# Depth of the raw weight staging pool in a two-layer macaron conv and stick-breaking attention kernel

A Trainium2 kernel in Tile, reviewed for correctness before it was run.

## The reference

~~~python
import math
import jax, jax.numpy as jnp
from jax import lax
import numpy as np
D_MODEL = 1024
BATCH = 1
SEQ = 256
DEPTH = 2
N_MIXERS = 2
N_CONV_LAYERS = (DEPTH + 1) // 2
N_ATTN_LAYERS = DEPTH // 2
D_FF = 2816
CONV_WIDTH = 31
N_HEADS = 16
HEAD_DIM = D_MODEL // N_HEADS
D_ATTN = N_HEADS * HEAD_DIM
BLOCK_Q = 128
RMS_EPS = 1e-6
LN_EPS = 1e-5
kernel_name = "macaron_conv_stickbreaking_hybrid"
def rms_norm(x, g):
    xf = x.astype(jnp.float32)
    y = xf * lax.rsqrt(jnp.mean(xf * xf, axis=-1, keepdims=True) + RMS_EPS)
    return (y * g.astype(jnp.float32)).astype(x.dtype)
def layer_norm(x, g, b):
    xf = x.astype(jnp.float32)
    mu = jnp.mean(xf, axis=-1, keepdims=True)
    var = jnp.mean(jnp.square(xf - mu), axis=-1, keepdims=True)
    y = (xf - mu) * lax.rsqrt(var + LN_EPS)
    return (y * g.astype(jnp.float32) + b.astype(jnp.float32)).astype(x.dtype)
def swiglu_ffn(h, w_in, w_out):
    gate, up = jnp.split(h @ w_in, 2, axis=-1)
    return (jax.nn.silu(gate) * up) @ w_out
def conformer_conv(h, w_pw1, b_pw1, w_dw, b_dw, ln_g, ln_b, w_pw2, b_pw2):
    val, gate = jnp.split(h @ w_pw1 + b_pw1, 2, axis=-1)
    u = val * jax.nn.sigmoid(gate)
    u = lax.conv_general_dilated(
        u, w_dw[:, None, :].astype(u.dtype),
        window_strides=(1,),
        padding=((CONV_WIDTH - 1, 0),),
        dimension_numbers=("NWC", "WIO", "NWC"),
        feature_group_count=D_MODEL,
    ) + b_dw
    u = jax.nn.silu(layer_norm(u, ln_g, ln_b))
    return u @ w_pw2 + b_pw2
def stick_breaking_attention(h, w_qkv, w_o):
    b, s, _ = h.shape
    qkv = (h @ w_qkv).reshape(b, s, 3, N_HEADS, HEAD_DIM)
    qkv = jnp.transpose(qkv, (2, 0, 3, 1, 4))
    q, k, v = qkv[0], qkv[1], qkv[2]
    n_blk = s // BLOCK_Q
    q_blocks = jnp.transpose(q.reshape(b, N_HEADS, n_blk, BLOCK_Q, HEAD_DIM), (2, 0, 1, 3, 4))
    starts = jnp.arange(n_blk, dtype=jnp.int32) * BLOCK_Q
    key_pos = jnp.arange(s, dtype=jnp.int32)
    scale = 1.0 / math.sqrt(HEAD_DIM)
    def one_block(args):
        qb, start = args
        z = jnp.einsum("bhqd,bhkd->bhqk", qb, k).astype(jnp.float32) * scale
        q_pos = start + jnp.arange(BLOCK_Q, dtype=jnp.int32)
        mask = key_pos[None, :] < q_pos[:, None]
        log_beta = jax.nn.log_sigmoid(z)
        log_1m = jnp.where(mask, log_beta - z, 0.0)
        suffix = lax.cumsum(log_1m, axis=3, reverse=True) - log_1m
        a = jnp.where(mask, jnp.exp(log_beta + suffix), 0.0)
        return jnp.einsum("bhqk,bhkd->bhqd", a.astype(v.dtype), v)
    out = lax.map(one_block, (q_blocks, starts))
    out = jnp.transpose(out, (1, 0, 3, 2, 4)).reshape(b, s, D_ATTN)
    return out @ w_o
def setup_inputs(seed: int = 0) -> dict:
    key = jax.random.key(seed)
    ks = jax.random.split(key, 16)
    f32 = jnp.float32
    nrm = lambda k, shape, scale: jax.random.normal(k, shape, f32) * scale
    return {
        "x": jax.random.normal(ks[0], (BATCH, SEQ, D_MODEL), f32),
        "norm_g": 1.0 + nrm(ks[1], (DEPTH, 3, D_MODEL), 0.01),
        "final_g": 1.0 + nrm(ks[2], (D_MODEL,), 0.01),
        "ffn_w_in": nrm(ks[3], (DEPTH, 2, D_MODEL, 2 * D_FF), D_MODEL ** -0.5),
        "ffn_w_out": nrm(ks[4], (DEPTH, 2, D_FF, D_MODEL), D_FF ** -0.5),
        "conv_w_pw1": nrm(ks[5], (N_CONV_LAYERS, D_MODEL, 2 * D_MODEL), D_MODEL ** -0.5),
        "conv_b_pw1": nrm(ks[6], (N_CONV_LAYERS, 2 * D_MODEL), 0.01),
        "conv_w_dw": nrm(ks[7], (N_CONV_LAYERS, CONV_WIDTH, D_MODEL), CONV_WIDTH ** -0.5),
        "conv_b_dw": nrm(ks[8], (N_CONV_LAYERS, D_MODEL), 0.01),
        "conv_ln_g": 1.0 + nrm(ks[9], (N_CONV_LAYERS, D_MODEL), 0.01),
        "conv_ln_b": nrm(ks[10], (N_CONV_LAYERS, D_MODEL), 0.01),
        "conv_w_pw2": nrm(ks[11], (N_CONV_LAYERS, D_MODEL, D_MODEL), D_MODEL ** -0.5),
        "conv_b_pw2": nrm(ks[12], (N_CONV_LAYERS, D_MODEL), 0.01),
        "attn_w_qkv": nrm(ks[13], (N_ATTN_LAYERS, D_MODEL, 3 * D_ATTN), D_MODEL ** -0.5),
        "attn_w_o": nrm(ks[14], (N_ATTN_LAYERS, D_ATTN, D_MODEL), D_ATTN ** -0.5),
    }
def reference(x, norm_g, final_g, ffn_w_in, ffn_w_out,
              conv_w_pw1, conv_b_pw1, conv_w_dw, conv_b_dw, conv_ln_g, conv_ln_b,
              conv_w_pw2, conv_b_pw2, attn_w_qkv, attn_w_o):
    for i in range(DEPTH):
        g = norm_g[i]
        x = x + 0.5 * swiglu_ffn(rms_norm(x, g[0]), ffn_w_in[i, 0], ffn_w_out[i, 0])
        h = rms_norm(x, g[1])
        j = i // N_MIXERS
        if i % N_MIXERS == 0:
            x = x + conformer_conv(h, conv_w_pw1[j], conv_b_pw1[j], conv_w_dw[j], conv_b_dw[j],
                                   conv_ln_g[j], conv_ln_b[j], conv_w_pw2[j], conv_b_pw2[j])
        else:
            x = x + stick_breaking_attention(h, attn_w_qkv[j], attn_w_o[j])
        x = x + 0.5 * swiglu_ffn(rms_norm(x, g[2]), ffn_w_in[i, 1], ffn_w_out[i, 1])
    return rms_norm(x, final_g)
_first_inputs = setup_inputs
def setup_inputs(seed=0):
    import zlib
    import numpy as np
    out = dict(_first_inputs(seed))
    spreads = {}
    factors = {'norm_g': 4.982,
     'final_g': 31.096,
     'conv_b_pw1': 8.0,
     'conv_b_dw': 14.248,
     'conv_ln_g': 38.644,
     'conv_ln_b': 40.73,
     'conv_b_pw2': 28.108}
    for name, (base, spread) in spreads.items():
        noise = np.random.default_rng([zlib.crc32(name.encode()), seed]).standard_normal(out[name].shape)
        drawn = base * np.exp(spread * noise) if base else spread * noise
        out[name] = __import__('jax').numpy.asarray(drawn.astype(out[name].dtype))
    for name, factor in factors.items():
        out[name] = (out[name] * factor).astype(out[name].dtype)
    return out
_narrow_inputs = setup_inputs
def setup_inputs(seed=0):
    out = dict(_narrow_inputs(seed))
    wider = {'final_g': 6.31, 'conv_ln_g': 5.26, 'conv_ln_b': 5.12, 'conv_b_pw2': 5.22}
    for name, times in wider.items():
        mean = out[name].mean()
        out[name] = (mean + times * (out[name] - mean)).astype(out[name].dtype)
    return out
_drawn_inputs = setup_inputs
def setup_inputs(seed=0):
    import zlib
    import numpy as np
    out = dict(_drawn_inputs(seed))
    spreads = {}
    factors = {}
    for name, (base, spread) in spreads.items():
        noise = np.random.default_rng([zlib.crc32(name.encode()), seed]).standard_normal(out[name].shape)
        drawn = base * np.exp(spread * noise) if base else spread * noise
        out[name] = __import__('jax').numpy.asarray(drawn.astype(out[name].dtype))
    for name, factor in factors.items():
        out[name] = (out[name] * factor).astype(out[name].dtype)
    return out
~~~

## The kernel before

This version passed the check below.

~~~python
from contextlib import ExitStack
import concourse.bass as bass
import concourse.tile as tile
from concourse import mybir
from concourse.masks import make_identity
from concourse._compat import with_exitstack
F32 = mybir.dt.float32
F32R = mybir.dt.float32r
BF16 = mybir.dt.bfloat16
AF = mybir.ActivationFunctionType
ALU = mybir.AluOpType
P = 128
D = 1024
KD = D // P
T = 2
DFF = 2816
NJ = DFF // 256
TAPS = 31
HEADS = 16
NPAIR = HEADS // 2
RMS_EPS = 1e-6
LN_EPS = 1e-5
NEG = -1.0e30
PAD = 224
@with_exitstack
def trunk_kernel(
    ctx: ExitStack,
    tc: tile.TileContext,
    x, norm_g, final_g, ffn_w_in, ffn_w_out,
    conv_w_pw1, conv_b_pw1, conv_w_dw, conv_b_dw, conv_ln_g, conv_ln_b,
    conv_w_pw2, conv_b_pw2, attn_w_qkv, attn_w_o,
    out,
):
    nc = tc.nc
    first_pool = ctx.enter_context(tc.tile_pool(name="first_pool", bufs=1))
    ring = ctx.enter_context(tc.tile_pool(name="ring", bufs=6))
    operands = ctx.enter_context(tc.tile_pool(name="operands", bufs=1))
    rawp = ctx.enter_context(tc.tile_pool(name="rawp", bufs=3))
    acts = ctx.enter_context(tc.tile_pool(name="acts", bufs=1))
    const = ctx.enter_context(tc.tile_pool(name="const", bufs=1))
    wk = ctx.enter_context(tc.tile_pool(name="wk", bufs=2))
    ps_u = ctx.enter_context(tc.tile_pool(name="ps_u", bufs=2, space=bass.MemoryType.PSUM))
    ps_t = ctx.enter_context(tc.tile_pool(name="ps_t", bufs=2, space=bass.MemoryType.PSUM))
    ps_v = ctx.enter_context(tc.tile_pool(name="ps_v", bufs=1, space=bass.MemoryType.PSUM))
    xt = [acts.tile([P, D], F32, name=f"x{t}") for t in range(T)]
    xv = x[0].rearrange("(t p) d -> t p d", p=P)
    ov = out[0].rearrange("(t p) d -> t p d", p=P)
    nc.gpsimd.memset(first_pool.tile([P, PAD], F32, name="pad"), 0.0)
    xT = operands.tile([P, T, KD, 2, P], F32R, name="xT")
    NG, NV = 48, 16 + 8
    grow = const.tile([NG, P], F32, name="grow")
    nc.scalar.dma_start(grow, norm_g.rearrange("i j (k p) -> (i j k) p", p=P))
    ident = const.tile([P, P], F32, name="ident")
    make_identity(nc, ident)
    vrow = const.tile([NV, P], F32, name="vrow")
    gvec = const.tile([P, NG], F32, name="gvec")
    vec = const.tile([P, NV], F32, name="vec")
    def load_rows_T(dst, src, n):
        ps = ps_t.tile([P, 512], F32, tag="tr", name="pst_vec")
        nc.tensor.transpose(ps[:, :n], src, ident[:n, :n])
        nc.vector.tensor_copy(dst, ps[:, :n])
    def load_vecs():
        r0 = 0
        for src in (
            conv_b_pw1.rearrange("i (k p) -> (i k) p", p=P),
            conv_b_dw.rearrange("i (k p) -> (i k) p", p=P),
        ):
            n = src.shape[0]
            load(vrow[r0 : r0 + n, :], src)
            r0 += n
        load_rows_T(vec, vrow, NV)
    B1, BD = 0, 16
    wd = const.tile([P, TAPS], F32, name="wd")
    wq = const.tile([P, 32, 8], F32, name="wq")
    ind = const.tile([P, 32], F32, name="ind")
    def load(dst, src):
        tc.keep_in_program_order(nc.sync.dma_start(dst, src))
    def load_conv_consts():
        load_vecs()
        nc.vector.tensor_reduce(
            ind, ident.rearrange("p (c i) -> p c i", i=4), axis=mybir.AxisListType.X, op=ALU.add
        )
        for dst, src in ((fg, conv_ln_g), (lnb, conv_ln_b)):
            load(dst, src[0:1, :].broadcast_to([P, D]))
        wrow = wk.tile([TAPS, P], F32, tag="sg", name="wrow")
        load(wrow, conv_w_dw[0, :, :P])
        ps = ps_t.tile([P, 512], F32, tag="tr", name="pst_wd")
        nc.tensor.transpose(ps[:, :TAPS], wrow, ident[:TAPS, :TAPS])
        nc.vector.tensor_copy(wd, ps[:, :TAPS])
        for b in range(2):
            rows = wk.tile([P, 4, 32], F32, tag="sg", name="rows")
            nc.gpsimd.memset(rows, 0.0)
            cols = slice(512 * b, 512 * b + 512)
            for m in range(8):
                i = 0 if m else 1
                load(
                    rows[16 * m : 16 * m + 16, i:, :],
                    conv_w_dw[0, 4 * m + i - 1 : 4 * m + 3, cols].rearrange("i (g c) -> g i c", c=32),
                )
            rowc = wk.tile([P, 32, 4], F32, tag="rowc", name="rowc")
            nc.gpsimd.tensor_copy(rowc, rows.rearrange("p i c -> p c i"))
            ps = ps_t.tile([P, 512], F32, tag="tr", name="pst_wq")
            nc.tensor.transpose(ps[:, :P], rowc.rearrange("p c i -> p (c i)"), ident)
            nc.vector.tensor_copy(
                wq[:, 16 * b : 16 * b + 16, :], ps[:, :P].rearrange("p (m g) -> p g m", g=16)
            )
    half = const.tile([P, 1], F32, name="half")
    nc.gpsimd.memset(half, -0.5)
    warm = const.tile([P, 1], F32, name="warm")
    nc.scalar.activation(warm, half, AF.Sigmoid)
    fg = const.tile([P, D], F32, name="fg")
    lnb = const.tile([P, D], F32, name="lnb")
    maskn = const.tile([P, P], BF16, name="maskn")
    identb = const.tile([P, P], BF16, name="identb")
    uid = [0]
    def nm(s):
        uid[0] += 1
        return f"{s}_{uid[0]}"
    def split(hi, lo, src, eng=None, copy=nc.scalar.copy):
        copy(hi, src)
        (eng or nc.vector).tensor_tensor(lo, src, hi.bitcast(F32), op=ALU.subtract)
    def load_w(src, shape, pieces=2):
        raw = rawp.tile([P, *shape], F32, tag="raw", name=nm("raw"))
        hi = ring.tile([P, *shape], F32R, tag="hi", name=nm("hi"))
        lo = ring.tile([P, *shape], F32R, tag="lo", name=nm("lo"))
        for c, s in enumerate(src):
            nc.sync.dma_start(raw[:, :, c, :], s)
        step = shape[0] // pieces
        for a in range(0, shape[0], step):
            ks = slice(a, a + step)
            split(hi[:, ks], lo[:, ks], raw[:, ks])
        return hi, lo
    def load_pairs(w, c0, c1, n, **kw):
        wv = w.rearrange("(k p) n -> p k n", p=P)
        return [
            load_w([wv[:, 4 * h : 4 * h + 4, c : c + n] for c in (c0, c1)], [4, 2, n], **kw) for h in range(2)
        ]
    def load_rows(w, k0, **kw):
        wv = w.rearrange("(k p) n -> p k n", p=P)
        hi, lo = load_w([wv[:, k0 : k0 + 2, :]], [2, 1, D], **kw)
        return hi[:, :, 0, :], lo[:, :, 0, :]
    def mm3(ps, lh, ll, rh, rl, start, stop):
        nc.tensor.matmul(ps, lh, rh, start=start, stop=False)
        nc.tensor.matmul(ps, lh, rl, start=False, stop=False)
        nc.tensor.matmul(ps, ll, rh, start=False, stop=stop)
    def rstd_of(ssum, scale, eps, name):
        v = wk.tile([P, 1], F32, tag="v1", bufs=4, name=nm("var"))
        nc.gpsimd.tensor_scalar(v, ssum, scale, eps, op0=ALU.mult, op1=ALU.add)
        r = wk.tile([P, 1], F32, tag=name, bufs=2, name=nm(name))
        nc.gpsimd.tensor_tensor(r, v, half, op=ALU.pow)
        return r
    def rms_stats(t):
        sq = wk.tile([P, D], F32, tag="sc4", name=nm("sq"))
        ss = wk.tile([P, 1], F32, tag="ss", bufs=4, name=nm("ss"))
        nc.scalar.activation(sq, xt[t], AF.Square, accum_out=ss)
        return rstd_of(ss, 1.0 / D, RMS_EPS, f"rstd{t}")
    def turn_x(t, q):
        ps = ps_t.tile([P, 4, P], F32, tag="tr", name=nm("ptr"))
        for i in range(4):
            k = 4 * q + i
            nc.tensor.transpose(ps[:, i, :], xt[t][:, k * P : (k + 1) * P], ident)
        return ps
    def gain(ps, gi, q):
        xg = wk.tile([P, 4, P], F32, tag="B", bufs=4, name=nm("xg"))
        g = gvec[:, gi * 8 + 4 * q : gi * 8 + 4 * q + 4]
        nc.vector.tensor_tensor(xg, ps, g.unsqueeze(2).broadcast_to([P, 4, P]), op=ALU.mult)
        return xg
    def operand(t):
        return xT[:, t, :, 0, :], xT[:, t, :, 1, :]
    def split_x(t, q, xg):
        h, l = operand(t)
        split(h[:, 4 * q : 4 * q + 4, :], l[:, 4 * q : 4 * q + 4, :], xg)
    def boundary(t, gi):
        for q in range(2):
            split_x(t, q, gain(turn_x(t, q), gi, q))
        return *operand(t), rms_stats(t)
    def u_step(ps, t, k, units):
        h, l = operand(t)
        wh, wl = units[k // 4]
        mm3(ps, h[:, k, :], l[:, k, :], wh[:, k % 4], wl[:, k % 4], k == 0, k == KD - 1)
    def u_mm(t, units, between=None):
        ps = ps_u.tile([P, 512], F32, tag="u", name=nm("psu"))
        for k in range(KD):
            u_step(ps, t, k, units)
            if between is not None and k == 2:
                between()
        return ps
    def u_cm(units):
        wts = [(h[:, k, :], l[:, k, :]) for h, l in units for k in range(h.shape[1])]
        ps = ps_u.tile([P, T, 2, P], F32, tag="u", name=nm("psc"))
        for k, (h, l) in enumerate(wts):
            last = k == KD - 1
            if not last:
                nc.tensor.matmul(ps, h, xT[:, :, k, :, :], start=k == 0, stop=False)
            nc.tensor.matmul(ps[:, :, 0, :], l, xT[:, :, k, 0, :], start=False, stop=False)
            if last:
                nc.tensor.matmul(ps, h, xT[:, :, k, :, :], start=False, stop=True)
        u = wk.tile([P, T, P], F32, tag="A", bufs=13, name=nm("u"))
        nc.scalar.copy(u, ps[:, :, 1, :])
        nc.vector.tensor_tensor(u, ps[:, :, 0, :], u, op=ALU.add)
        return u
    def row_rstd(hTs):
        pr = ps_t.tile([P, T, P], F32, tag="tr", name=nm("pr"))
        for t in range(T):
            rb = wk.tile([P, P], F32, tag="A", bufs=13, name=nm("rb"))
            nc.gpsimd.tensor_copy(rb, hTs[t][2].broadcast_to([P, P]))
            nc.tensor.transpose(pr[:, t, :], rb, ident)
        rrow = acts.tile([P, T, P], F32, tag="rrow", name=nm("rrow"))
        nc.vector.tensor_copy(rrow, pr)
        return rrow
    def ffn(i, f, gi, hTs, next_gi, first=None, start=None, hook=None, final=False):
        w_in, w_out = ffn_w_in[i, f], ffn_w_out[i, f]
        act, aT = {}, {}
        def gate(t, j, ps):
            rstd = hTs[t][2]
            s = wk.tile([P, 256], F32, tag="A", bufs=13, name=nm("s"))
            nc.scalar.activation(s, ps[:, 0:256], AF.Sigmoid, scale=rstd)
            p = wk.tile([P, 256], F32, tag="A", bufs=13, name=nm("p"))
            nc.vector.scalar_tensor_tensor(p, ps[:, 0:256], rstd, s, op0=ALU.mult, op1=ALU.mult)
            a = wk.tile([P, 256], F32, tag="A", bufs=13, name=nm("a"))
            nc.vector.scalar_tensor_tensor(a, ps[:, 256:512], rstd, p, op0=ALU.mult, op1=ALU.mult)
            act[t, j] = a
        def A(t, j):
            a = act.pop((t, j))
            pt = ps_t.tile([P, 2, P], F32, tag="tr", name=nm("ptr"))
            for q in range(2):
                nc.tensor.transpose(pt[:, q, :], a[:, q * P : (q + 1) * P], ident)
            ah = operands.tile([P, 2, P], F32R, tag="H", bufs=4, name=nm("ah"))
            al = operands.tile([P, 2, P], F32R, tag="L", bufs=4, name=nm("al"))
            split(ah, al, pt)
            aT[t, j] = [ah[:, q, :] for q in range(2)], [al[:, q, :] for q in range(2)]
        def C(j, units, rrow):
            hs, ls = [], []
            for q in range(2):
                for c in range(2):
                    u = u_cm([w[:, :, c, q * P : (q + 1) * P] for w in unit] for unit in units)
                    if c == 0:
                        nc.vector.tensor_tensor(u, u, rrow, op=ALU.mult)
                        a = wk.tile([P, T, P], F32, tag="A", bufs=13, name=nm("s"))
                        nc.scalar.activation(a, u, AF.Sigmoid)
                        nc.vector.tensor_tensor(a, a, u, op=ALU.mult)
                        nc.gpsimd.tensor_tensor(a, a, rrow, op=ALU.mult)
                    else:
                        nc.vector.tensor_tensor(a, a, u, op=ALU.mult)
                ah = operands.tile([P, T, P], F32R, tag="H", bufs=4, name=nm("ah"))
                al = operands.tile([P, T, P], F32R, tag="L", bufs=4, name=nm("al"))
                split(ah, al, a)
                hs.append(ah)
                ls.append(al)
            for t in range(T):
                aT[t, j] = [h[:, t, :] for h in hs], [l[:, t, :] for l in ls]
        def V(t, j, unit, qs=(0, 1)):
            ah, al = aT[t, j]
            wh, wl = unit
            order = [(0, 0), (0, 1), (1, 0), (1, 1)]
            if j == NJ - 1:
                order = [(0, 0), (1, 0), (0, 1), (1, 1)]
            if j == NJ - 1 and t == T - 1 and final:
                order = [(0, 0), (1, 0), (0, 2), (1, 2), (0, 3), (1, 3)]
            for q, n in order:
                if q not in qs:
                    continue
                ns = columns(n)
                bank = pv[t][ns.start // 512]
                mm3(
                    bank[:, ns.start % 512 : ns.start % 512 + ns.stop - ns.start],
                    ah[q], al[q], wh[:, q, ns], wl[:, q, ns],
                    j == 0 and q == 0, j == NJ - 1 and q == 1 and n != 2,
                )
        def columns(n):
            return slice(n * 512, n * 512 + 512) if n < 2 else slice(n * 256, n * 256 + 256)
        def add(t, ns):
            nc.vector.scalar_tensor_tensor(
                xt[t][:, ns], pv[t][ns.start // 512][:, ns.start % 512 : ns.start % 512 + ns.stop - ns.start],
                0.5, xt[t][:, ns], op0=ALU.mult, op1=ALU.add,
            )
        def end(t):
            for n in range(2):
                add(t, columns(n))
            return boundary(t, next_gi)
        def end_final(t):
            sq = wk.tile([P, D], F32, tag="sc4", name=nm("sq"))
            o = wk.tile([P, D], F32, tag="sc4", name=nm("o"))
            v = None
            for n in (0, 2, 3) if t else (0, 1):
                ns = columns(n)
                add(t, ns)
                ss = wk.tile([P, 1], F32, tag="ss", bufs=4, name=nm("ss"))
                nc.scalar.activation(sq[:, ns], xt[t][:, ns], AF.Square, accum_out=ss)
                v, before = wk.tile([P, 1], F32, tag="v1", bufs=4, name=nm("var")), v
                nc.vector.tensor_scalar(
                    v, ss, 1.0 / D, RMS_EPS if before is None else before, op0=ALU.mult, op1=ALU.add
                )
                if n == 0:
                    nc.vector.tensor_tensor(xt[t][:, ns], xt[t][:, ns], fg[:, ns], op=ALU.mult)
            rstd = wk.tile([P, 1], F32, tag="rstd0", name=nm("rstd"))
            nc.gpsimd.tensor_tensor(rstd, v, half, op=ALU.pow)
            for n in range(2):
                ns = columns(n)
                if n == 0:
                    nc.scalar.activation(o[:, ns], xt[t][:, ns], AF.Copy, scale=rstd)
                else:
                    nc.vector.scalar_tensor_tensor(o[:, ns], xt[t][:, ns], rstd, fg[:, ns], op0=ALU.mult, op1=ALU.mult)
                (nc.sync if n else nc.scalar).dma_start(ov[t][:, ns], o[:, ns])
        lead = start(gate) if start else 1
        pv = [
            [ps_v.tile([P, 512], F32, tag=f"v{t}{n}", name=nm("psv")) for n in range(2)]
            for t in range(T)
        ]
        outs, vus = [None, None], []
        for j in range(NJ):
            if j == 0 and first:
                units = first
            elif not start or j >= lead:
                units = load_pairs(w_in, 256 * j, DFF + 256 * j, 256, pieces=2 if j else 4)
            if j == 0 or j >= lead:
                vus += [load_rows(w_out, 2 * c) for c in range(len(vus), j + 1)]
            if j == lead:
                rrow = row_rstd(hTs)
            if j < lead:
                if not start:
                    for t in range(T):
                        gate(t, j, u_mm(t, units))
                for t in range(T):
                    A(t, j)
            else:
                C(j, units, rrow)
            if j == NJ - 1:
                V(0, j - 1, vus[j - 1])
                V(1, j - 1, vus[j - 1], (0,))
                V(0, j, vus[j])
                finish = end_final if final else end
                outs[0] = finish(0)
                V(1, j - 1, vus[j - 1], (1,))
                V(1, j, vus[j])
                outs[1] = finish(1)
            elif j:
                for t in range(T):
                    V(t, j - 1, vus[j - 1])
            if j == 5 and hook:
                hook()
        return outs
    def conv(hTs, next_gi, next_w):
        H = TAPS
        SW = H - 3 + T * P
        acc = [
            operands.tile([P, T * P], F32, tag="HL"[k // 4], bufs=4, name=nm("acc")) for k in range(KD)
        ]
        up, sks, wbs, vunits = [], {}, [], []
        units = {}
        def fetch(srcs, shape):
            raw = rawp.tile([P, *shape], F32, tag="raw", name=nm("raw"))
            for c, src in enumerate(srcs):
                nc.sync.dma_start(raw[:, :, c, :], src)
            return [raw, shape]
        def cast(unit):
            raw, shape = unit
            hi = ring.tile([P, *shape], F32R, tag="hi", name=nm("hi"))
            lo = ring.tile([P, *shape], F32R, tag="lo", name=nm("lo"))
            for k in range(shape[0]):
                split(hi[:, k], lo[:, k], raw[:, k])
            unit[:] = hi, lo
        def fetch_chunk(w, c0, c1, h):
            wv = w.rearrange("(k p) n -> p k n", p=P)
            return fetch([wv[:, 4 * h : 4 * h + 4, c : c + 2 * P] for c in (c0, c1)], [4, 2, 2 * P])
        def fetch_in(e, h):
            units.setdefault(e, []).append(fetch_chunk(conv_w_pw1[0], 2 * e * P, D + 2 * e * P, h))
        def fetch_out(c):
            wv = conv_w_pw2[0].rearrange("(k p) n -> p k n", p=P)
            vunits.append(fetch([wv[:, 2 * c : 2 * c + 2, :]], [2, 1, D]))
        pending = []
        def finish():
            if pending:
                pending.pop()()
        def U(e, t, *todo):
            def between():
                finish()
                for f, *args in todo:
                    f(*args)
            ps = u_mm(t, units[e], between=between)
            vg = wk.tile([P, 4, P], F32, tag="B", bufs=4, name=nm("vg"))
            nc.scalar.activation(vg, ps, AF.Copy, scale=hTs[t][2])
            def gate():
                pt = ps_t.tile([P, 4, P], F32, tag="tr", name=nm("ptr"))
                for q in range(4):
                    nc.tensor.transpose(pt[:, q, :], vg[:, q, :], ident)
                for q, k in enumerate((2 * e, 2 * e + 1)):
                    s = wk.tile([P, P], F32, tag="sg", name=nm("sg"))
                    nc.scalar.activation(s, pt[:, 2 + q, :], AF.Sigmoid, bias=vec[:, B1 + 8 + k : B1 + 9 + k])
                    nc.vector.scalar_tensor_tensor(
                        up[k][:, H + t * P : H + (t + 1) * P],
                        pt[:, q, :], vec[:, B1 + k : B1 + k + 1], s, op0=ALU.add, op1=ALU.mult,
                    )
                    if e == 3:
                        shifted(k, *((0, SW - P), (SW - P, SW))[t])
                    elif t == T - 1 and k:
                        shifted(k, 0, SW)
            pending.append(gate)
        def weights(e):
            wb = ring.tile([P, 2, 32, 32], F32, tag=("hi", "lo")[e % 2], name=nm("wb"))
            for i in range(2) if e else (1,):
                k = 2 * e + i
                nc.vector.tensor_tensor(
                    wb[:, i],
                    ind.unsqueeze(1).broadcast_to([P, 32, 32]),
                    wq[:, 4 * k : 4 * k + 4, :].rearrange("p g m -> p (g m)").unsqueeze(2)
                    .broadcast_to([P, 32, 32]),
                    op=ALU.mult,
                )
            wbs.append(wb)
        def shifted(k, a, b):
            if k not in sks:
                sks[k] = wk.tile([P, 4, SW], F32, tag="sk", bufs=4, name=nm("sk"))
            for g in range(4):
                v = up[k][32 * g : 32 * g + 32, a:b]
                nc.sync.dma_start(
                    sks[k][:, g, a:b], bass.AP(tensor=v.tensor, offset=v.offset, ap=[v.ap[0], [1, 4], [1, b - a]])
                )
        def taps(k, tb, nt, pool, tag):
            wb, sk = wbs[k // 2][:, k % 2], sks[k]
            pc = pool.tile([P, nt * P], F32, tag=tag, name=nm("pc"))
            for m in range(8):
                for g in range(4):
                    c = 4 * m + tb * P
                    nc.tensor.matmul(
                        pc[32 * g : 32 * g + 32, :], wb[:, 8 * g + m, :], sk[:, g, c : c + nt * P],
                        start=m == 0, stop=m == 7,
                    )
                if m == 3:
                    finish()
            nc.scalar.activation(
                acc[k][:, tb * P : (tb + nt) * P], pc, AF.Identity, bias=vec[:, BD + k : BD + k + 1]
            )
        def taps_dve(a, b):
            for tau in range(a, b):
                src, w = up[0][:, tau + 1 : tau + 1 + T * P], wd[:, tau : tau + 1]
                if tau == 0:
                    nc.vector.tensor_scalar(acc[0], src, w, vec[:, BD : BD + 1], op0=ALU.mult, op1=ALU.add)
                else:
                    nc.vector.scalar_tensor_tensor(acc[0], src, w, acc[0], op0=ALU.mult, op1=ALU.add)
        stats, pls, ms = {}, {}, {}
        def norm_in(t, q):
            if t not in stats:
                stats[t] = wk.tile([P, 2, 6], F32, tag="st", name=nm("st"))
            pl = ps_v.tile([P, 4, P], F32, tag=f"v{t}{q}", name=nm("pl"))
            for i in range(4):
                nc.tensor.transpose(pl[:, i, :], acc[4 * q + i][:, t * P : (t + 1) * P], ident)
            nc.vector.bn_stats(stats[t][:, q, :], pl.rearrange("p k c -> p (k c)"))
            pls[t, q] = pl
        def norm(t):
            st = stats[t]
            mv = wk.tile([P, 2], F32, tag="mv", name=nm("mv"))
            nc.vector.bn_aggr(mv, st.rearrange("p a b -> p (a b)"))
            rstd = rstd_of(mv[:, 1:2], 1.0, LN_EPS, "lnr")
            halves = [slice(512 * q, 512 * q + 512) for q in range(2)]
            zs = [wk.tile([P, 512], F32, tag="B", bufs=4, name=nm("z")) for _ in halves]
            ms[t] = [wk.tile([P, 512], F32, tag="B", bufs=4, name=nm("m")) for _ in halves]
            for q, qs in enumerate(halves):
                pl = pls[t, q].rearrange("p k c -> p (k c)")
                nc.vector.scalar_tensor_tensor(
                    zs[q], pl, mv[:, 0:1], fg[:, qs], op0=ALU.subtract, op1=ALU.mult
                )
            for z, m, qs in zip(zs, ms[t], halves):
                nc.vector.scalar_tensor_tensor(z, z, rstd, lnb[:, qs], op0=ALU.mult, op1=ALU.add)
                nc.scalar.activation(m, z, AF.Sigmoid)
            for z, m in zip(zs, ms[t]):
                nc.vector.tensor_tensor(m, z, m, op=ALU.mult)
        def turn(t, q):
            pt = ps_t.tile([P, 4, P], F32, tag="tr", name=nm("ptr"))
            for i in range(4):
                nc.tensor.transpose(pt[:, i, :], ms[t][q][:, i * P : (i + 1) * P], ident)
            ks = slice(4 * q, 4 * q + 4)
            split(xT[:, t, ks, 0, :], xT[:, t, ks, 1, :], pt)
        def out_mm(t, n, between=None):
            ns = slice(n * 512, (n + 1) * 512)
            pv = ps_v.tile([P, 512], F32, tag=f"v{t}{n}", name=nm("psv"))
            for k in range(KD):
                wh, wl = vunits[k // 2]
                mm3(
                    pv, xT[:, t, k, 0, :], xT[:, t, k, 1, :], wh[:, k % 2, 0, ns], wl[:, k % 2, 0, ns],
                    k == 0, k == KD - 1,
                )
                if between is not None and k == 2:
                    between()
            nc.vector.tensor_tensor(xt[t][:, ns], pv, xt[t][:, ns], op=ALU.add)
        for _ in range(KD):
            up.append(wk.tile([P, H + T * P], F32, tag="A", bufs=13, name=nm("up")))
            nc.gpsimd.memset(up[-1][:, :H], 0.0)
        outs, nxt = [], []
        E = mybir.EngineType
        with tc.manual_schedule(engines={E.PE, E.SP, E.Activation, E.DVE}):
            fetch_in(0, 0)
            fetch_in(0, 1)
            fetch_in(1, 0)
            for unit in units[0]:
                cast(unit)
            fetch_in(1, 1)
            fetch_in(2, 0)
            U(0, 0, (cast, units[1][0]))
            fetch_in(2, 1)
            U(0, 1, (cast, units[1][1]))
            fetch_in(3, 0)
            U(1, 0, (weights, 0), (cast, units[2][0]), (taps_dve, 0, 5))
            fetch_in(3, 1)
            b2 = wk.tile([P, D], F32, tag="sc4", name="b2")
            nc.sync.dma_start(b2, conv_b_pw2[0:1, :].broadcast_to([P, D]))
            U(1, 1, (cast, units[2][1]), (taps_dve, 5, 10))
            fetch_out(0)
            U(2, 0, (weights, 1), (cast, units[3][0]), (taps_dve, 10, 13))
            fetch_out(1)
            taps(1, 0, T, ps_v, "v11")
            taps_dve(13, 19)
            U(2, 1, (cast, units[3][1]), (taps_dve, 19, 22))
            fetch_out(2)
            taps(2, 0, T, ps_v, "v01")
            taps_dve(22, 28)
            U(3, 0, (weights, 2), (cast, vunits[0]), (cast, vunits[1]))
            fetch_out(3)
            nxt.append(fetch_chunk(next_w, 0, DFF, 0))
            taps(3, 0, T, ps_v, "v11")
            taps_dve(28, TAPS)
            U(3, 1, (weights, 3), (cast, vunits[2]))
            nxt.append(fetch_chunk(next_w, 0, DFF, 1))
            taps(4, 0, 1, ps_v, "v01")
            norm_in(0, 0)
            cast(vunits[3])
            taps(5, 0, 1, ps_v, "v11")
            for t in range(T):
                nc.vector.tensor_tensor(xt[t], xt[t], b2, op=ALU.add)
            taps(6, 0, 1, ps_u, "u")
            taps(7, 0, 1, ps_u, "u")
            cast(nxt[0])
            taps(4, 1, 1, ps_u, "u")
            norm_in(0, 1)
            taps(5, 1, 1, ps_u, "u")
            norm(0)
            norm_in(1, 0)
            taps(6, 1, 1, ps_u, "u")
            taps(7, 1, 1, ps_u, "u")
            turn(0, 0)
            turn(0, 1)
            norm_in(1, 1)
            norm(1)
            out_mm(0, 0)
            def turn_1():
                for q in range(2):
                    turn(1, q)
            out_mm(0, 1, turn_1)
            cast(nxt[1])
            out_mm(1, 0)
            outs.append(boundary(0, next_gi))
            out_mm(1, 1)
        outs.append(boundary(1, next_gi))
        return outs, nxt
    def attention(hTs, next_gi):
        scale = 1.0 / 8.0
        wv = attn_w_qkv[0].rearrange("(k p) (c n) -> p k c n", p=P, c=3)
        nc.gpsimd.memset(maskn, 0.0)
        nc.gpsimd.affine_select(
            out=maskn, in_=maskn, compare_op=ALU.is_gt, fill=NEG, base=0, pattern=[[-1, P]], channel_multiplier=1
        )
        make_identity(nc, identb)
        W0, W1 = P + 1, 2 * P + 1
        WS = W0 + W1
        ones = wk.tile([P, WS], F32, tag="sk", bufs=4, name="ones")
        nc.gpsimd.memset(ones, 0.0)
        nc.gpsimd.memset(ones[:, P : P + 1], 1.0)
        nc.gpsimd.memset(ones[:, WS - 1 : WS], 1.0)
        nbs = []
        for i in range(2):
            nb = wk.tile([P, WS], F32, tag="sk", bufs=4, name=f"nb{i}")
            nc.gpsimd.memset(nb, 0.0)
            nbs.append(nb)
        vs, qks, atts, aTs, oTs, vus, outs = {}, {}, {}, {}, {}, {}, []
        def load_v(g, pieces=2):
            return [
                load_w([wv[:, 4 * h : 4 * h + 4, 2, g * 512 : g * 512 + 512]], [4, 1, 512], pieces=pieces)
                for h in range(2)
            ]
        def project_v(g, t, units):
            ps = u_mm(t, units)
            if t == 0:
                vs[g] = wk.tile([P, T, 512], F32, tag="sc4", name=nm("vs"))
            nc.scalar.activation(vs[g][:, t, :], ps, AF.Copy, scale=hTs[t][2])
        def load_qk(p):
            return load_w([wv[:, :, c, p * P : (p + 1) * P] for c in range(2)], [KD, 2, P])
        def project_qk(p, c, unit):
            u = u_cm([[w[:, :, c, :] for w in unit]])
            if c == 0:
                qks[p] = wk.tile([P, 2, T, P], F32, tag="B", bufs=4, name=nm("qk"))
            nc.gpsimd.tensor_tensor(qks[p][:, c], u, rrow, op=ALU.mult)
        def scores(p):
            qk = qks.pop(p)
            halves = [slice(64 * e, 64 * e + 64) for e in range(2)]
            pzs = [ps_v.tile([P, 3, P], F32, tag=f"v1{e}", name=nm("pz")) for e in range(2)]
            for q, ks in ((0, slice(0, 1)), (1, slice(0, 2))):
                for pz, es in zip(pzs, halves):
                    nc.tensor.matmul(
                        pz[:, q : 2 * q + 1, :], qk[es, 0, q, :], qk[es, 1, ks, :], start=True, stop=False
                    )
                for pz in pzs:
                    nc.tensor.matmul(pz[:, 2 * q, :], identb, maskn, start=False, stop=True)
            for e in range(2):
                pz, nb = pzs[e], nbs[e]
                be = wk.tile([P, 3, P], F32, tag="B", bufs=4, name=nm("be"))
                nc.scalar.activation(nb[:, 0:P], pz[:, 0, :], AF.Sigmoid, scale=-scale)
                nc.scalar.activation(
                    nb[:, W0 : W0 + 2 * P], pz[:, 1:3, :].rearrange("p a b -> p (a b)"), AF.Sigmoid, scale=-scale
                )
                nc.scalar.activation(be, pz, AF.Sigmoid, scale=scale)
                sc = wk.tile([P, WS], F32, tag="A", bufs=13, name=nm("scan"))
                nc.vector.tensor_tensor_scan(
                    sc[:, ::-1], nb[:, ::-1], ones[:, ::-1], 1.0, op0=ALU.mult, op1=ALU.add
                )
                a = wk.tile([P, 3, P], F32, tag="A", bufs=13, name=nm("aa"))
                nc.vector.tensor_tensor(a[:, 0, :], be[:, 0, :], sc[:, 1 : P + 1], op=ALU.mult)
                nc.vector.tensor_tensor(
                    a[:, 1:3, :].rearrange("p a b -> p (a b)"), be[:, 1:3, :].rearrange("p a b -> p (a b)"),
                    sc[:, W0 + 1 :], op=ALU.mult,
                )
                atts[p, e] = a
        def transpose_a(p):
            for e in range(2):
                a = atts.pop((p, e))
                pa = ps_t.tile([P, 3, P], F32, tag="tr", name=nm("pa"))
                for c in range(3):
                    nc.tensor.transpose(pa[:, c, :], a[:, c, :], ident)
                aT = wk.tile([P, 3, P], F32, tag="A", bufs=13, name=nm("aT"))
                nc.vector.tensor_copy(aT, pa)
                aTs[p, e] = aT
        def weigh(p):
            po = ps_v.tile([P, T, P], F32, tag="v00", name=nm("po"))
            v0, v1 = (vs[p // 4][:, t, p % 4 * P : (p % 4 + 1) * P] for t in range(T))
            at = [aTs.pop((p, e)) for e in range(2)]
            halves = [slice(64 * e, 64 * e + 64) for e in range(2)]
            for aT, es in zip(at, halves):
                nc.tensor.matmul(po[es, :, :], v0[:, es], aT[:, 0:2, :], start=True, stop=False)
            for aT, es in zip(at, halves):
                nc.tensor.matmul(po[es, 1, :], v1[:, es], aT[:, 2, :], start=False, stop=True)
            oh = operands.tile([P, T, P], F32R, tag="H", bufs=4, name=nm("oh"))
            ol = operands.tile([P, T, P], F32R, tag="L", bufs=4, name=nm("ol"))
            split(oh, ol, po)
            oTs[p] = (oh, ol)
        def wo(g, t, ns=(0, 1)):
            if g not in vus:
                vus[g] = load_rows(attn_w_o[0], 2 * g)
            wh, wl = vus[g]
            for n in ns:
                cs = slice(n * 512, (n + 1) * 512)
                ps = ps_u.tile([P, 512], F32, tag="u", name=nm("pwo"))
                for q in range(2):
                    oh, ol = oTs[2 * g + q]
                    mm3(ps, oh[:, t, :], ol[:, t, :], wh[:, q, cs], wl[:, q, cs], q == 0, q == 1)
                nc.vector.tensor_tensor(xt[t][:, cs], ps, xt[t][:, cs], op=ALU.add)
        vu = load_v(0, 4)
        project_v(0, 0, vu)
        rrow = row_rstd(hTs)
        for i in range(NPAIR):
            unit = load_qk(i)
            project_qk(i, 0, unit)
            if i == 1:
                project_v(0, 1, vu)
            project_qk(i, 1, unit)
            if i >= 2:
                transpose_a(i - 2)
            if i >= 1:
                scores(i - 1)
            if i == 3:
                vu = load_v(1)
            if i in (3, 4):
                project_v(1, i - 3, vu)
            if i >= 2:
                weigh(i - 2)
            if i == 5:
                wo(0, 0)
                wo(0, 1)
        last = NPAIR - 1
        transpose_a(last - 1)
        scores(last)
        wo(1, 0)
        wo(1, 1)
        weigh(last - 1)
        wo(2, 0)
        transpose_a(last)
        wo(2, 1, (0,))
        weigh(last)
        wo(2, 1, (1,))
        for t in range(T):
            wo(3, t)
            outs.append(boundary(t, next_gi))
        return outs
    hTs = []
    def start(gate):
        wv = ffn_w_in[0, 0].rearrange("(k p) (c n) -> p k c n", p=P, c=2)
        spare = ps_v.tile([P, P], F32, tag="v11", name="spare")
        units = [[], []]
        def keep_busy(n):
            for _ in range(n):
                nc.tensor.transpose(spare, ident, ident)
        def fetch(j):
            for h in range(2):
                raw = rawp.tile([P, 4, 2, 256], F32, tag="raw", name=nm("raw"))
                for k in range(4):
                    nc.sync.dma_start(raw[:, k], wv[:, 4 * h + k, :, 256 * j : 256 * j + 256])
                units[j].append([raw])
        def cast(j, k, eng=None):
            unit = units[j][k // 4]
            if k % 4 == 0:
                unit += [
                    ring.tile([P, 4, 2, 256], F32R, tag=tag, name=nm(tag)) for tag in ("hi", "lo")
                ]
            raw, hi, lo = unit
            split(hi[:, k % 4], lo[:, k % 4], raw[:, k % 4], eng)
        def mm(j, *steps):
            for t, k in steps:
                u_step(ps[j][t], t, k, [unit[1:] for unit in units[j]])
        E = mybir.EngineType
        with tc.manual_schedule(engines={E.PE, E.SP, E.Activation, E.DVE}):
            for n in range(2):
                nc.sync.dma_start(xt[0][:, n * 512 : n * 512 + 512], xv[0][:, n * 512 : n * 512 + 512])
            nc.sync.dma_start(xt[1], xv[1])
            fetch(0)
            fetch(1)
            ps = [[ps_u.tile([P, 512], F32, tag="u", name=nm("psu")) for _ in range(T)]]
            ps.append([ps_v.tile([P, 512], F32, tag=f"v{t}0", name=nm("psu")) for t in range(T)])
            keep_busy(9)
            load_rows_T(gvec, grow, NG)
            pts = [turn_x(0, q) for q in range(2)]
            xgs = [gain(pts[q], 0, q) for q in range(2)]
            for q in range(2):
                split_x(0, q, xgs[q])
            keep_busy(8)
            pts = [turn_x(1, q) for q in range(2)]
            cast(0, 0)
            xgs = [gain(pts[0], 0, 0)]
            cast(0, 1, nc.gpsimd)
            xgs.append(gain(pts[1], 0, 1))
            split_x(1, 0, xgs[0])
            mm(0, (0, 0))
            cast(0, 2)
            split_x(1, 1, xgs[1])
            mm(0, (0, 1))
            cast(0, 3, nc.gpsimd)
            mm(0, (0, 2), (1, 0))
            rstds = [rms_stats(0)]
            cast(0, 4)
            mm(0, (1, 1), (1, 2), (0, 3))
            cast(0, 5)
            rstds.append(rms_stats(1))
            hTs.extend((*operand(t), rstds[t]) for t in range(T))
            mm(0, (1, 3), (0, 4))
            cast(0, 6)
            mm(0, (1, 4), (0, 5))
            cast(0, 7)
            mm(0, (1, 5), (0, 6))
            cast(1, 0)
            mm(0, (0, 7))
            gate(0, 0, ps[0][0])
            mm(0, (1, 6), (1, 7))
            cast(1, 1)
            gate(1, 0, ps[0][1])
            for k in range(6):
                mm(1, (0, k), (1, k))
                cast(1, k + 2)
            mm(1, (0, 6), (0, 7))
            gate(0, 1, ps[1][0])
            mm(1, (1, 6), (1, 7))
            gate(1, 1, ps[1][1])
        return 2
    hTs = ffn(0, 0, 0, hTs, 1, start=start, hook=load_conv_consts)
    hTs, first = conv(hTs, 2, ffn_w_in[0, 1])
    hTs = ffn(0, 1, 2, hTs, 3, first=first)
    hTs = ffn(1, 0, 3, hTs, 4)
    hTs = attention(hTs, 5)
    nc.sync.dma_start(fg, final_g.rearrange("(o d) -> o d", o=1).broadcast_to([P, D]))
    ffn(1, 1, 5, hTs, None, final=True)
_INS = [
    "x", "norm_g", "final_g", "ffn_w_in", "ffn_w_out", "conv_w_pw1", "conv_b_pw1", "conv_w_dw", "conv_b_dw",
    "conv_ln_g", "conv_ln_b", "conv_w_pw2", "conv_b_pw2", "attn_w_qkv", "attn_w_o",
]
def kernel(**inputs):
    import numpy as np
    import concourse.bacc as bacc
    from concourse.bass_utils import run_bass_kernel_spmd
    nc = bacc.Bacc("TRN2", target_bir_lowering=False, num_devices=1, dynamic_dma_scratch_size=1024)
    arrays, args = {}, []
    for name in _INS:
        a = np.ascontiguousarray(inputs[name])
        arrays[f"in_{name}_dram"] = a
        args.append(
            nc.dram_tensor(f"in_{name}_dram", a.shape, mybir.dt.from_np(a.dtype), kind="ExternalInput").ap()
        )
    o = nc.dram_tensor("out_dram", (1, T * P, D), F32, kind="ExternalOutput").ap()
    with tile.TileContext(nc) as tc:
        trunk_kernel(tc, *args, o)
    r = run_bass_kernel_spmd(nc, [arrays], core_ids=[0])
    return r.results[0]["out_dram"]
~~~

## The change

Apart from the depthwise `conv_w_dw`, every weight matrix arrives by DMA as an fp32 chunk in a `raw` tile of `rawp`, and is then split into an F32R high part and low part in `ring` for the three-product matmuls. The change gives the `raw` tag a fourth slot, so that one more chunk can be in flight while earlier chunks are being split. At the start, the four chunks of `fetch(0)` and `fetch(1)` can then all be issued without waiting for a split to free a slot. The conv stage likewise gains one chunk of prefetch, and the arithmetic is unchanged.

~~~diff
--- before.py
+++ after.py
@@ -34,9 +34,9 @@
     nc = tc.nc
     first_pool = ctx.enter_context(tc.tile_pool(name="first_pool", bufs=1))
     ring = ctx.enter_context(tc.tile_pool(name="ring", bufs=6))
     operands = ctx.enter_context(tc.tile_pool(name="operands", bufs=1))
-    rawp = ctx.enter_context(tc.tile_pool(name="rawp", bufs=3))
+    rawp = ctx.enter_context(tc.tile_pool(name="rawp", bufs=4))
     acts = ctx.enter_context(tc.tile_pool(name="acts", bufs=1))
     const = ctx.enter_context(tc.tile_pool(name="const", bufs=1))
     wk = ctx.enter_context(tc.tile_pool(name="wk", bufs=2))
     ps_u = ctx.enter_context(tc.tile_pool(name="ps_u", bufs=2, space=bass.MemoryType.PSUM))
~~~

## The check

The check is the build for the chip, then a run in the instruction-level simulator with its race detector on. The run must end, and the outputs must be finite and agree with the reference within bounds. The ways it can end:

A. it passes
B. a data race: two accesses to the same memory (SBUF, PSUM or DRAM) that nothing orders, a PSUM bank conflict among them
C. a semaphore race: a wait that different increments can meet, or an increment or clear that is not ordered with a wait and can change what the wait sees
D. deadlock or hang: instructions wait on each other for ever, whether the build finds the cycle, the simulator stops, or the run times out
E. NaN or inf turns up in an output or on the way
F. wrong values: finite, but they differ from the reference by more than the check allows
G. a read of memory that was never written or still holds another tile's data, or an access out of bounds
H. the build refuses the kernel: no space, an operand or instruction that the hardware rules do not allow, or a check of the builder such as low-precision accumulation
I. the chip stops the program with an error

## The review, before the run

The only edit is `rawp` from `bufs=3` to `bufs=4`. A deeper pool costs SBUF space and loosens waits, so space comes first.

**SBUF, bytes per partition.** All pools are entered through `ctx.enter_context` and live to the end of the kernel, so their sizes add. A tag takes its `bufs` times its largest tile. Small tiles are rounded up to 32 bytes here.

- `first_pool`: `[P, 224]` F32 is 896.
- `ring`: tags `hi` and `lo`, six slots each. `[4, 2, 256]`, `[2, 1, D]`, `[KD, 2, P]`, `[4, 1, 512]` and `wb` `[2, 32, 32]` are all 2048 words, or 8192 bytes. 12 × 8192 = 98304.
- `operands`: `xT` holds 2·8·2·128 words, 16384 bytes. `H` and `L` have four slots of 1024 each. Total 24576.
- `acts`: two `x` tiles of 4096 and `rrow` of 1024 make 9216.
- `const`: `fg` and `lnb` 8192; `grow`, `ident`, `vrow` 1536; `wq` 1024; `maskn` and `identb` 512; the small ones about 608. About 11872.
- `wk`:
  - `A` has 13 slots, and its largest tile is `sc` with WS = 386 words, 1544 bytes rounded to 1568. That is 20384.
  - `sk` is 4 × 4·284·4 = 18176.
  - `B` is 4 × 2048 = 8192.
  - `sc4` is 2 × 4096 = 8192.
  - `sg` and `rowc` are 2048 together; the statistics tags are about 640.
  - Total about 57632.

Without `rawp` this is about 202496. The old `rawp` of 3 × 8192 = 24576 gives about 227072. The new one of 4 × 8192 = 32768 gives about 235264.

The Trainium skill's SBUF page puts the backed memory of a trn2 partition at 224 KiB, which is 229376 bytes, with the DMA descriptor scratch taken out of it. The kernel has already shrunk that scratch with `dynamic_dma_scratch_size=1024`, leaving about 228352. The old version fitted with roughly 1.3 KB to spare. The new one is about 6.9 KB over, and exceeds even the whole 229376 by about 5.9 KB.

Rounding cannot rescue it. Dropping all padding saves well under 1 KB. The large terms are exact: 12 ring slots, four raw slots, `xT`, `sk`, `sc4` and `B`. No pool closes early, and a tag's slots are not lent to another tag, so no overlay of lifetimes recovers the missing bytes. Allocation should fail during the build, before any instruction is simulated.

**PSUM.** `ps_u` has two banks, `ps_t` two, and `ps_v` one each for `v00`, `v01`, `v10`, `v11`. That is exactly eight and unchanged.

**Ordering and reuse of raw tiles.** The DMA writes `raw`; `split` reads it through `copy(hi, src)` and the subtraction. Tile orders both reads before the slot is written again. A fourth slot only removes waits, so no new race arises.

**Deadlock.** In `start`, `fetch(0)` and `fetch(1)` need four raw slots; with three the last waited for an earlier unit's casts, and with four it does not wait. In `conv` and `load_w` the order is the same with more slack. Ring slots are unchanged.

**Semaphores.** Tile generates them all; the kernel has no hand-written waits.

**Shapes, dtypes, reads of unwritten memory.** No access pattern or tile shape changes. `pad` is written but never read. The `raw` halves are fully written by their DMAs before the split.

**Numerics.** The split, the three matmuls, the norms and the scan are as in the version that passed.

The place that deserves the least trust is the `rawp` pool line against the SBUF total. The remaining doubt is whether the allocator offers more than 223 KiB per partition or packs pools in a way not visible here.

Chances: A 4%, B 0.5%, C 0.3%, D 0.7%, E 0.2%, F 0.3%, G 0.5%, H 93%, I 0.5%.

Forecast: H.

## The result

The version was refused by the build.

~~~text
ValueError: Not enough space for pool "wk" with 56.28125 kb per partition, max_allocated=0 in MemoryType.SB. There was 49.375 kb per partition left
  Pool allocated at kernel.py:41
  line 795, in kernel: trunk_kernel(tc, *args, o)
~~~

## Why

The fault is one line: `rawp = ctx.enter_context(tc.tile_pool(name="rawp", bufs=4))`. The pool has one tag, `raw`. Its tiles, such as `[P, 4, 2, 256]` in F32, take 2048 words or 8192 bytes per partition, so the fourth slot costs 8192 bytes. The old layout did not have that much free.

The message names `wk`, not `rawp`. The diff header puts `nc = tc.nc` at line 34, which makes line 38 the edited `rawp` line and line 41 the `wk` line. `wk` is the last SBUF pool opened, so it is the one that finds too little left. Its own size did not change.

The first figure in the message can be recounted exactly, the second to within 160 bytes of what the code suggests:

- The tool says `wk` needs 56.28125 kb, which is 57632 bytes. Counted from the code, with small tiles rounded up to 32 bytes, it is:
  - `A` 13 × 1568 = 20384
  - `sk` 4 × 4544 = 18176
  - `B` 8192
  - `sc4` 8192
  - `sg` and `rowc` 2048
  - the small statistics tags 640

  These add to exactly 57632.
- The tool says 49.375 kb was left, which is 50560 bytes. The pools opened before `wk` take 896 + 98304 + 24576 + 32768 + 9216 + 11872 = 177632 bytes.

The shortfall is 57632 − 50560 = 7072 bytes. With three slots, 8192 more bytes would be left. That is 58752 against a need of 57632, so 1120 bytes spare. This agrees with the earlier version having passed.

No repair is shown. The smallest one supported is to put `bufs=3` back. That gives the printed version before the change, which passed the check, and it cures the overflow rather than hiding it.

To keep four slots, at least 7072 bytes must come from elsewhere. Removing the `pad` tile of `first_pool` yields only 896. One slot fewer in one of the two `ring` tags would yield 8192, which is enough by arithmetic. It would also change which weight tiles may be live together, so its effect on scheduling is open (not run). PSUM, the matmuls, the DMA calls and the numerics have nothing to do with the refusal.

Some things are not settled. The two totals imply a capacity of 177632 + 50560 = 228192 bytes. That is 160 less than 229376 minus the 1024 of `dynamic_dma_scratch_size=1024`, and nothing shown says what holds those bytes. The meaning of `max_allocated=0` is not shown. Whether a fourth slot would give right results or more speed if it fitted is not run.

## On a chip

No program was produced, so nothing could run on a chip. The limit is nevertheless physical: the Trainium skill's SBUF page gives trn2 224 KiB (229376 bytes) of backed memory per partition and an unbacked hole above it. The pools as counted from the code need 235264 bytes, so this layout could not fit even with no scratch reserved.

## The review in hindsight

The review was right, and the deciding step was adding up every pool instead of stopping at "A fourth slot only removes waits". Its `wk` total, "Total about 57632", is exactly the tool's 56.28125 kb. Noting that "No pool closes early" justified adding all the pools together.

Its budget was slightly generous. It took 228352 bytes as usable, while the tool's figure together with the review's own pool sizes implies 228192. The old version therefore had 1120 bytes spare, not "roughly 1.3 KB", and the true excess is 7072 bytes, where the review's totals give 6912. It also wrote byte counts divided by 1000 as KB beside figures in KiB, so "about 6.9 KB" matches the tool's 6.90625 kb gap partly by coincidence. None of this could alter the forecast, because the total exceeded the whole partition.

## What to carry to other kernels

When a change raises `bufs`, multiply the added slots by the largest tile of every tag it applies to, and compare that with the free bytes in the whole partition. Add up all pools that are open together, taking each tag placed without `offset=` as slots times its largest padded tile. A space error may name a later, untouched pool, so compare its shortfall with the size of the recent change before trimming the pool it names.
